# Loading V through the sync queue with a cast on VectorE, and a four-slot ring of one-quad output stores

A Trainium2 kernel in Tile, reviewed for correctness before it was run.

## The reference

~~~python
import numpy as np
def setup_inputs():
    batch, n_heads, seq, head_dim = 8, 12, 1024, 64
    return {
        "attn_weights": np.random.randn(batch, n_heads, seq, seq).astype(np.float32),
        "v": np.random.randn(batch, n_heads, seq, head_dim).astype(np.float32),
    }
def reference(attn_weights: np.ndarray, v: np.ndarray) -> np.ndarray:
    return np.einsum('bhqs,bhsd->bhqd', attn_weights, v).astype(np.float32)
import numpy as _np_drawn
_drawn = setup_inputs
def setup_inputs():
    _np_drawn.random.seed(5946337)
    return _drawn()
~~~

## The kernel before

This version passed the check below.

~~~python
from contextlib import ExitStack
import concourse.bass as bass
import concourse.tile as tile
from concourse import bass_utils, mybir
from concourse.bass import ds, ts
from concourse._compat import with_exitstack
@with_exitstack
def kernel_body(
    ctx: ExitStack,
    tc: tile.TileContext,
    attn_weights: bass.AP,
    v: bass.AP,
    out: bass.AP,
):
    nc = tc.nc
    fp32 = mybir.dt.float32
    bf16 = mybir.dt.bfloat16
    PE, DVE, ACT = (getattr(mybir.EngineType, x) for x in ("PE", "DVE", "Activation"))
    B, H, Q, S = attn_weights.shape
    D = v.shape[-1]
    NH = B * H
    P = 128
    VH = 4
    VP = P // VH
    G = Q // VP // 2
    GH = G // 2
    HP = P // 2
    KW = S // (2 * P)
    SB = S // P
    VB = S // VP // SB
    NV = NH // VH
    NU = 2 * NV
    HELD_FROM = NV - 8
    BY_SYNC = NV - 4
    LOOPED = HELD_FROM
    NO = 8 + 2
    SMALL_AT = (33,)
    HALVED = NU - 2
    def slot(q):
        return q % 4 if q < LOOPED + 2 else q - LOOPED + 2
    attn_q = attn_weights.rearrange("b (hq four) (p r) s -> (b hq) (four p) (r s)", four=VH, p=VP)
    out_q = out.rearrange("b (hq four) (p r) d -> (b hq) (four p) (r d)", four=VH, p=VP)
    out_2 = out.rearrange("b h q d -> (b h) q d").rearrange(
        "(hq two four) (p r) d -> hq (four p) two (r d)", two=2, four=VH, p=VP
    )
    v_2 = v.rearrange("b h q d -> (b h) q d").rearrange(
        "(hq two four) (p r) d -> hq (four p) two (r d)", two=2, four=VH, p=VP
    )
    def on_dve(g):
        return g % 8 in (0, 2, 4, 5, 7)
    def count_of(g):
        return sum(on_dve(x) == on_dve(g) for x in range(g + 1))
    PER_DVE = sum(on_dve(g) for g in range(G))
    PER_ACT = G - PER_DVE
    with tc.tile_critical(no_gpsimd_drain=True):
        sem = tc.alloc_semaphore
        sb = lambda name, shape, dt: nc.alloc_sbuf_tensor(name, shape, dt).ap()
        ident = sb("ident", [P, P], fp32)
        spread = sb("spread", [P, VB, P], bf16)
        abf = [sb(f"abf{i}", [P, G, S], bf16) for i in range(2)]
        at = sb("at", [P, G, KW, P, 2], bf16)
        vr = sb("vr", [P, 2, VB, SB * D], bf16)
        vbf = sb("vbf", [P, SB, VH, D], bf16)
        ot = sb("ot", [P, GH, P], fp32)
        osb = sb("osb", [P, NO, 2 * G, D], fp32)
        v32 = osb[:, ds(NO - 2, 2)].rearrange("p n r d -> p (n r d)")
        small = sb("small", [16, 2, 16, 16], fp32)
        bank = [nc.alloc_psum_tensor(f"bank{i}", [P, 512], fp32).ap() for i in range(8)]
        pt = [b.rearrange("p (k j) -> p k j", k=KW) for b in bank[:4]]
        po = bank[4:6]
        px = bank[6:8]
        s_abf = [sem(f"s_abf{i}") for i in range(2)]
        s_second = {n: sem(f"s_second{n}") for n in range(HALVED, NU)}
        s_v0, s_v = sem("s_v0"), sem("s_v")
        s_osb = [sem(f"s_osb{i}") for i in range(2)]
        s_held, s_end, s_small = sem("s_held"), sem("s_end"), sem("s_small")
        s_t = {True: sem("s_t_dve"), False: sem("s_t_act")}
        s_sp = [sem("s_sp_dve"), sem("s_sp_act")]
        s_m = [sem("s_m_dve"), sem("s_m_act")]
        s_back = sem("s_back")
        s_cp = [sem(f"s_cp{g}") for g in range(G - 4)]
        s_last = [sem("s_last_dve"), sem("s_last_act")]
        s_ot = [sem(f"s_ot{h}") for h in range(2)]
        s_vbf = [sem(f"s_vbf{h}") for h in range(2)]
        s_out, s_fin = sem("s_out"), [sem("s_fin0"), sem("s_fin1")]
        s_memset, s_const, s_vr = sem("s_memset"), sem("s_const"), sem("s_vr")
        s_half, s_free = sem("s_half"), sem("s_free")
        pe = nc.tensor
        def transpose_g(a, g, n):
            if g >= 4:
                pe.wait_ge(s_cp[g - 4], n)
            words = a[:, g].bitcast(fp32).rearrange("p (c k) -> p k c", k=KW)
            for k in range(KW):
                last = pe.matmul(
                    out=pt[g % 4][:, k],
                    lhsT=words[:, k],
                    rhs=ident,
                    is_transpose=True,
                    start=(k == 0),
                    stop=(k == KW - 1),
                )
            last.then_inc(s_t[on_dve(g)])
        def spread_v(two, banks):
            for h, ps in enumerate(banks):
                rows = ds(h * VP, VP)
                for b in range(VB):
                    last = pe.matmul(
                        out=ps,
                        lhsT=spread[rows, b],
                        rhs=vr[rows, two, b],
                        start=(b == 0),
                        stop=(b == VB - 1),
                    )
                last.then_inc(s_sp[h % 2])
        def transpose_back(parts=((0, 4, px[0]), (4, 4, px[1]))):
            for j0, jn, ps in parts:
                for j in range(jn):
                    last = pe.matmul(
                        out=ps[:, ds(j * P, P)],
                        lhsT=ot[:, j0 + j],
                        rhs=ident,
                        is_transpose=True,
                        start=(j == 0),
                        stop=(j == jn - 1),
                    )
                last.then_inc(s_back)
        def multiply(outs, h, half):
            n = 0
            for kw in range(KW):
                for par in range(2):
                    last = pe.matmul(
                        out=outs,
                        lhsT=vbf[:, 2 * kw + par, h],
                        rhs=at[:, ds(half * GH, GH), kw, ds(h * VP, VP), par],
                        start=(n == 0),
                        stop=(n == SB - 1),
                    )
                    n += 1
            return last
        def wait_both(s, n):
            for x in s:
                pe.wait_ge(x, n)
        def pe_unit(i, n, loaded, it):
            pe.wait_ge(*loaded)
            for g in range(G):
                if g == GH:
                    pe.wait_ge(s_half, n)
                transpose_g(abf[i], g, n)
            wait_both(s_ot, n)
            if i == 0:
                pe.wait_ge(s_vr, it)
                odd = pe.snap((it - 1) % 2)
                with pe.If(odd > 0):
                    spread_v(1, po + px)
                with pe.Else():
                    spread_v(0, po + px)
                wait_both(s_vbf, it * 2)
            transpose_back()
            wait_both(s_last, n)
            for hp in range(2):
                for h in range(2):
                    for half in range(2):
                        outs = po[hp][ds(half * D, D), ds(h * GH * VP, GH * VP)]
                        last = multiply(outs, 2 * hp + h, half)
                last.then_inc(s_m[hp])
        pe.wait_ge(s_const, 1 + VH)
        with nc.Fori(1, NV + 1, 1, engines=(PE,)) as it:
            loaded = pe.snap(it * 16)
            second = pe.snap(it * 2)
            first = pe.snap(second - 1)
            pe_unit(0, first, (s_abf[0], loaded), it)
            pe_unit(1, second, (s_abf[1], loaded), it)
        wait_both(s_ot, NU + 1)
        transpose_back()
        def engine(dve):
            eng = nc.vector if dve else nc.scalar
            copy = nc.vector.tensor_copy if dve else nc.scalar.copy
            per = PER_DVE if dve else PER_ACT
            e = 0 if dve else 1
            def spread_copy(h, ps, count):
                eng.wait_ge(s_sp[e], count)
                copy(
                    out=vbf[:, :, h], in_=ps.rearrange("p (k d) -> p k d", k=SB)
                ).then_inc(s_vbf[e])
            def back_copy(rows, j0, jn, ps, count):
                eng.wait_ge(s_back, count)
                return copy(
                    out=rows.rearrange("p (half j) d -> p j half d", half=2)[:, ds(j0, jn)],
                    in_=ps[:, ds(0, jn * P)].rearrange("p (j half d) -> p j half d", half=2, d=D),
                )
            def rows_of(n):
                return osb[:, slot(n // 2), ds(n % 2 * G, G)]
            def back_copies(rows, count, free=None):
                if free is not None:
                    eng.wait_ge(s_free, free)
                for k in range(2):
                    last = back_copy(rows, 4 * k, 4, px[k], count + k + 1)
                last.then_inc(s_out)
            def copy_g(g, count):
                eng.wait_ge(s_t[dve], count)
                ins = copy(
                    out=at[:, g].rearrange("c k j two -> c (k j two)"),
                    in_=bank[g % 4].bitcast(bf16),
                )
                if g < G - 4:
                    ins.then_inc(s_cp[g])
                elif g == (G - 1 if dve else G - 2):
                    ins.then_inc(s_last[e])
            def product(count):
                eng.wait_ge(s_m[e], count)
                copy(
                    out=ot.rearrange("c j (h p) -> c h j p", h=VH)[:, ds(2 * e, 2)],
                    in_=po[e].rearrange("c (h j p) -> c h j p", h=2, j=GH),
                ).then_inc(s_ot[e])
            mine = [g for g in range(G) if on_dve(g) == dve]
            def unit(n, base, rows, free):
                of_t, of_sp, of_back, of_m = base
                for g in mine:
                    copy_g(g, of_t + (n * per + count_of(g)))
                if n % 2 == 0:
                    spread_copy(e, po[e], of_sp + (n + 1))
                    spread_copy(2 + e, px[e], of_sp + (n + 2))
                if not dve:
                    back_copies(rows, of_back + 2 * n, free)
                product(of_m + (n + 1))
            un, iters = (2, NV) if dve else (8, LOOPED // 4)
            with nc.Fori(1, iters + 1, 1, engines=(DVE if dve else ACT,)) as it:
                base = [eng.snap(it * (un * k) - un * k) for k in (per, 1, 2, 1)]
                of_free = None if dve else eng.snap(it * 2 - 1)
                for n in range(un):
                    rows = osb[:, (n - 1) // 2 % 4, ds((n - 1) % 2 * G, G)]
                    free = of_free + n // 4 if n in (1, 5) and not dve else None
                    unit(n, base, rows, free)
            for n in range(un * iters, NU):
                free = LOOPED // 2 + 1 if n == un * iters + 1 else None
                unit(n, (0, 0, 0, 0), rows_of(n - 1), free)
            k = 1 - e
            back_copy(rows_of(NU - 1), 4 * k, 4, px[k], 2 * NU + k + 1).then_inc(s_fin[k])
        nc.vector.memset(ident, 0.0).then_inc(s_memset)
        nc.vector.memset(spread, 0.0).then_inc(s_memset)
        for h in range(2):
            nc.vector.memset(ot[:, :, ds(h * HP, HP)], 0.0).then_inc(s_ot[h])
        nc.vector.wait_ge(s_v0, 16 * 4)
        nc.vector.tensor_copy(out=vr.rearrange("p two b x -> p (two b x)"), in_=v32).then_inc(s_vr, 2)
        engine(True)
        engine(False)
        pool = nc.gpsimd
        def load_attn(n):
            pieces = [(0, G)] if n < HALVED else [(0, GH), (GH, GH)]
            for g0, gn in pieces:
                pool.dma_start(
                    out=abf[n % 2][:, ds(g0, gn)].rearrange("p g s -> p (g s)"),
                    in_=attn_q[n // 2][:, ds((n % 2 * G + g0) * S, gn * S)],
                ).then_inc(s_abf[n % 2] if g0 == 0 else s_second[n], 16)
        def load_v(iv):
            pool.dma_start(
                out=vr.rearrange("p two b x -> p two (b x)"), in_=v_2[iv]
            ).then_inc(s_v, 16)
        def store(q, fours, eng, done):
            eng.wait_ge(s_out, 2 * (q + fours) + 1)
            at_slot = osb[:, ds(slot(q), fours)].rearrange("p n r d -> p n (r d)")
            eng.dma_start(
                out=out_2[q // 2] if fours == 2 else out_q[q],
                in_=at_slot if fours == 2 else at_slot[:, 0],
                **({"single_packet": True} if eng is pool else {}),
            ).then_inc(done, 16)
        def store_2(q):
            store(q, 2, pool, s_osb[q // 2 % 2] if q < HELD_FROM else s_held)
        load_attn(0)
        load_attn(1)
        pool.wait_ge(s_memset, 2)
        pool.affine_select(
            out=ident,
            in_=ident,
            compare_op=mybir.AluOpType.not_equal,
            fill=1.0,
            base=0,
            pattern=[[-1, P]],
            channel_multiplier=1,
        ).then_inc(s_const)
        for h in range(VH):
            pool.wait_ge(s_const, h + 1)
            pool.affine_select(
                out=spread[ds(h * VP, VP)],
                in_=spread[ds(h * VP, VP)],
                compare_op=mybir.AluOpType.not_equal,
                fill=1.0,
                base=0,
                pattern=[[1, VB], [-1, P]],
                channel_multiplier=VB,
            ).then_inc(s_const)
        for n in range(NU - 2):
            q, i = n // 2, n % 2
            if i == 0 and q % 2 == 1 and q + 1 < NV:
                for s in s_sp:
                    pool.wait_ge(s, 2 * q + 2)
                load_v((q + 1) // 2)
            pool.wait_ge(s_t[True], (n + 1) * PER_DVE)
            load_attn(n + 2)
            if i == 0 and q % 2 == 0 and 0 < q <= HELD_FROM:
                store_2(q - 2)
        for q in range(HELD_FROM, BY_SYNC, 2):
            store_2(q)
        pool.drain()
        v32_2 = v32.rearrange("p (two x) -> p two x", two=2)
        for two, p0, pn in ((0, 0, P), (1, 0, 96), (1, 96, 22), (1, 118, 10)):
            nc.sync.dma_start(
                out=v32_2[ds(p0, pn), two], in_=v_2[0][ds(p0, pn), two]
            ).then_inc(s_v0, 16)
        nc.sync.sem_inc(s_free, 2)
        nc.sync.wait_ge(s_const, 1 + VH)
        for n in range(-2, NU - 2):
            if n + 2 < HALVED:
                nc.sync.wait_ge(s_abf[n % 2], 16 * ((n + 2) // 2 + 1))
            else:
                nc.sync.wait_ge(s_second[n + 2], 16)
            nc.sync.sem_inc(s_half)
            if n in SMALL_AT:
                for k in range(1, 16):
                    nc.sync.dma_start(
                        out=small[0:k, SMALL_AT.index(n), k, 0 : k + 1], in_=ident[0:k, 0 : k + 1]
                    ).then_inc(s_small, 16)
            if n >= 0 and n % 2 == 0:
                q = n // 2
                if q % 2 == 1 and q + 1 < NV:
                    nc.sync.wait_ge(s_v, 16 * ((q + 1) // 2))
                    nc.sync.sem_inc(s_vr, 2)
                if q % 2 == 1 and 1 < q <= HELD_FROM:
                    nc.sync.wait_ge(s_osb[(q - 3) // 2 % 2], 16 * ((q - 3) // 4 + 1))
                    nc.sync.sem_inc(s_free)
        store(NV - 4, 2, nc.sync, s_end)
        store(NV - 2, 1, nc.sync, s_end)
        rows = osb[:, slot(NV - 1)].rearrange("p (u half j) d -> p u half j d", u=2, half=2)
        outs = out_q[NV - 1].rearrange("p (u half j d) -> p u half j d", u=2, half=2, j=GH)
        nc.sync.wait_ge(s_out, NU)
        nc.sync.dma_start(out=outs[:, 0], in_=rows[:, 0]).then_inc(s_end, 16)
        for k in range(2):
            nc.sync.wait_ge(s_fin[k], 1)
            js = ds(4 * k, 4)
            nc.sync.dma_start(out=outs[:, 1, :, js], in_=rows[:, 1, :, js]).then_inc(s_end, 16)
        for k in range(2):
            nc.sync.wait_ge(s_osb[k], 16 * (HELD_FROM // 4))
        nc.sync.wait_ge(s_held, 16 * (BY_SYNC - HELD_FROM) // 2)
        nc.sync.wait_ge(s_end, 16 * 5)
        nc.sync.wait_ge(s_small, 16 * 15 * len(SMALL_AT))
_INS = ['attn_weights', 'v']
_OUTS = [((8, 12, 1024, 64), 'float32')]
def kernel(**inputs):
    import numpy as _np
    import concourse.bacc as _bacc
    import concourse.tile as _tile
    from concourse import mybir as _mybir
    from concourse.bass_utils import run_bass_kernel_spmd as _run
    nc = _bacc.Bacc("TRN2", target_bir_lowering=False, num_devices=1)
    arrays, args = {}, []
    for name in _INS:
        a = _np.ascontiguousarray(inputs[name])
        if a.dtype.kind in "iu":
            a = a.astype(_np.int64)
        arrays[f"in_{name}_dram"] = a
        args.append(nc.dram_tensor(f"in_{name}_dram", a.shape, _mybir.dt.from_np(a.dtype), kind="ExternalInput").ap())
    for i, (shape, dtype) in enumerate(_OUTS):
        dt = _mybir.dt.from_np(_np.dtype(dtype))
        args.append(nc.dram_tensor(f"out_{i}_dram", shape, dt, kind="ExternalOutput").ap())
    with _tile.TileContext(nc) as tc:
        kernel_body(tc, *args)
    r = _run(nc, [arrays], core_ids=[0])
    got = tuple(r.results[0][f"out_{i}_dram"] for i in range(len(_OUTS)))
    return got[0]
~~~

## The change

The change takes the V loads and most output stores off the GpSimd queue, so that queue mainly streams attention weights. V now arrives as fp32 on the sync queue, one quad of heads at a time, in a two-slot staging area inside the unused tail of `osb`. VectorE casts each quad to bf16 into `vr`. The first sixteen quads are stored singly by the sync engine through a ring of four `osb` slots with one semaphore each, and ScalarE is released slot by slot through `s_free`.

~~~diff
--- before.py
+++ after.py
@@ -32,21 +32,20 @@
     NU = 2 * NV
     HELD_FROM = NV - 8
     BY_SYNC = NV - 4
     LOOPED = HELD_FROM
+    RING = 4
     NO = 8 + 2
-    SMALL_AT = (33,)
+    SMALL_AT = (HELD_FROM,)
     HALVED = NU - 2
     def slot(q):
         return q % 4 if q < LOOPED + 2 else q - LOOPED + 2
     attn_q = attn_weights.rearrange("b (hq four) (p r) s -> (b hq) (four p) (r s)", four=VH, p=VP)
     out_q = out.rearrange("b (hq four) (p r) d -> (b hq) (four p) (r d)", four=VH, p=VP)
     out_2 = out.rearrange("b h q d -> (b h) q d").rearrange(
         "(hq two four) (p r) d -> hq (four p) two (r d)", two=2, four=VH, p=VP
     )
-    v_2 = v.rearrange("b h q d -> (b h) q d").rearrange(
-        "(hq two four) (p r) d -> hq (four p) two (r d)", two=2, four=VH, p=VP
-    )
+    v_q = v.rearrange("b (hq four) (p r) d -> (b hq) (four p) (r d)", four=VH, p=VP)
     def on_dve(g):
         return g % 8 in (0, 2, 4, 5, 7)
     def count_of(g):
         return sum(on_dve(x) == on_dve(g) for x in range(g + 1))
@@ -62,18 +61,18 @@
         vr = sb("vr", [P, 2, VB, SB * D], bf16)
         vbf = sb("vbf", [P, SB, VH, D], bf16)
         ot = sb("ot", [P, GH, P], fp32)
         osb = sb("osb", [P, NO, 2 * G, D], fp32)
-        v32 = osb[:, ds(NO - 2, 2)].rearrange("p n r d -> p (n r d)")
+        v32 = osb[:, ds(NO - 2, 2)].rearrange("p n r d -> p n (r d)")
         small = sb("small", [16, 2, 16, 16], fp32)
         bank = [nc.alloc_psum_tensor(f"bank{i}", [P, 512], fp32).ap() for i in range(8)]
         pt = [b.rearrange("p (k j) -> p k j", k=KW) for b in bank[:4]]
         po = bank[4:6]
         px = bank[6:8]
         s_abf = [sem(f"s_abf{i}") for i in range(2)]
         s_second = {n: sem(f"s_second{n}") for n in range(HALVED, NU)}
-        s_v0, s_v = sem("s_v0"), sem("s_v")
-        s_osb = [sem(f"s_osb{i}") for i in range(2)]
+        s_v0, s_v = [sem(f"s_v0_{i}") for i in range(2)], [sem(f"s_v_{i}") for i in range(2)]
+        s_osb = [sem(f"s_osb{i}") for i in range(RING)]
         s_held, s_end, s_small = sem("s_held"), sem("s_end"), sem("s_small")
         s_t = {True: sem("s_t_dve"), False: sem("s_t_act")}
         s_sp = [sem("s_sp_dve"), sem("s_sp_act")]
         s_m = [sem("s_m_dve"), sem("s_m_act")]
@@ -212,37 +211,47 @@
                     out=ot.rearrange("c j (h p) -> c h j p", h=VH)[:, ds(2 * e, 2)],
                     in_=po[e].rearrange("c (h j p) -> c h j p", h=2, j=GH),
                 ).then_inc(s_ot[e])
             mine = [g for g in range(G) if on_dve(g) == dve]
-            def unit(n, base, rows, free):
+            def cast_v(two):
+                return nc.vector.tensor_copy(
+                    out=vr[:, two].rearrange("p b x -> p (b x)"), in_=v32[:, two]
+                ).then_inc(s_vr)
+            def unit(n, base, rows, free, of_v=None):
                 of_t, of_sp, of_back, of_m = base
                 for g in mine:
                     copy_g(g, of_t + (n * per + count_of(g)))
                 if n % 2 == 0:
                     spread_copy(e, po[e], of_sp + (n + 1))
                     spread_copy(2 + e, px[e], of_sp + (n + 2))
                 if not dve:
                     back_copies(rows, of_back + 2 * n, free)
+                if of_v is not None and n % 2 == 1:
+                    eng.wait_ge(s_v[n // 2], of_v)
+                    cast_v(n // 2)
                 product(of_m + (n + 1))
-            un, iters = (2, NV) if dve else (8, LOOPED // 4)
+            if dve:
+                for two, count in ((0, 1), (1, 3)):
+                    nc.vector.wait_ge(s_v0[two], 16 * count)
+                    cast_v(two)
+            un, iters = (4, NV // 2 - 1) if dve else (2 * RING, LOOPED // RING)
             with nc.Fori(1, iters + 1, 1, engines=(DVE if dve else ACT,)) as it:
                 base = [eng.snap(it * (un * k) - un * k) for k in (per, 1, 2, 1)]
-                of_free = None if dve else eng.snap(it * 2 - 1)
+                of_free = None if dve else eng.snap(it * RING - (RING - 1))
+                of_v = eng.snap(it * 16) if dve else None
                 for n in range(un):
                     rows = osb[:, (n - 1) // 2 % 4, ds((n - 1) % 2 * G, G)]
-                    free = of_free + n // 4 if n in (1, 5) and not dve else None
-                    unit(n, base, rows, free)
+                    free = of_free + n // 2 if n % 2 == 1 and not dve else None
+                    unit(n, base, rows, free, of_v)
             for n in range(un * iters, NU):
-                free = LOOPED // 2 + 1 if n == un * iters + 1 else None
+                free = n // 2 + 1 if n in (2 * LOOPED + 1, 2 * LOOPED + 3) else None
                 unit(n, (0, 0, 0, 0), rows_of(n - 1), free)
             k = 1 - e
             back_copy(rows_of(NU - 1), 4 * k, 4, px[k], 2 * NU + k + 1).then_inc(s_fin[k])
         nc.vector.memset(ident, 0.0).then_inc(s_memset)
         nc.vector.memset(spread, 0.0).then_inc(s_memset)
         for h in range(2):
             nc.vector.memset(ot[:, :, ds(h * HP, HP)], 0.0).then_inc(s_ot[h])
-        nc.vector.wait_ge(s_v0, 16 * 4)
-        nc.vector.tensor_copy(out=vr.rearrange("p two b x -> p (two b x)"), in_=v32).then_inc(s_vr, 2)
         engine(True)
         engine(False)
         pool = nc.gpsimd
         def load_attn(n):
@@ -251,22 +260,16 @@
                 pool.dma_start(
                     out=abf[n % 2][:, ds(g0, gn)].rearrange("p g s -> p (g s)"),
                     in_=attn_q[n // 2][:, ds((n % 2 * G + g0) * S, gn * S)],
                 ).then_inc(s_abf[n % 2] if g0 == 0 else s_second[n], 16)
-        def load_v(iv):
-            pool.dma_start(
-                out=vr.rearrange("p two b x -> p two (b x)"), in_=v_2[iv]
-            ).then_inc(s_v, 16)
         def store(q, fours, eng, done):
             eng.wait_ge(s_out, 2 * (q + fours) + 1)
             at_slot = osb[:, ds(slot(q), fours)].rearrange("p n r d -> p n (r d)")
             eng.dma_start(
                 out=out_2[q // 2] if fours == 2 else out_q[q],
                 in_=at_slot if fours == 2 else at_slot[:, 0],
                 **({"single_packet": True} if eng is pool else {}),
             ).then_inc(done, 16)
-        def store_2(q):
-            store(q, 2, pool, s_osb[q // 2 % 2] if q < HELD_FROM else s_held)
         load_attn(0)
         load_attn(1)
         pool.wait_ge(s_memset, 2)
         pool.affine_select(
@@ -289,46 +292,41 @@
                 pattern=[[1, VB], [-1, P]],
                 channel_multiplier=VB,
             ).then_inc(s_const)
         for n in range(NU - 2):
-            q, i = n // 2, n % 2
-            if i == 0 and q % 2 == 1 and q + 1 < NV:
-                for s in s_sp:
-                    pool.wait_ge(s, 2 * q + 2)
-                load_v((q + 1) // 2)
             pool.wait_ge(s_t[True], (n + 1) * PER_DVE)
             load_attn(n + 2)
-            if i == 0 and q % 2 == 0 and 0 < q <= HELD_FROM:
-                store_2(q - 2)
         for q in range(HELD_FROM, BY_SYNC, 2):
-            store_2(q)
+            store(q, 2, pool, s_held)
         pool.drain()
-        v32_2 = v32.rearrange("p (two x) -> p two x", two=2)
         for two, p0, pn in ((0, 0, P), (1, 0, 96), (1, 96, 22), (1, 118, 10)):
-            nc.sync.dma_start(
-                out=v32_2[ds(p0, pn), two], in_=v_2[0][ds(p0, pn), two]
-            ).then_inc(s_v0, 16)
-        nc.sync.sem_inc(s_free, 2)
+            nc.sync.dma_start(out=v32[ds(p0, pn), two], in_=v_q[two][ds(p0, pn)]).then_inc(
+                s_v0[two], 16
+            )
+        nc.sync.sem_inc(s_half, HALVED)
+        nc.sync.sem_inc(s_free, RING)
         nc.sync.wait_ge(s_const, 1 + VH)
-        for n in range(-2, NU - 2):
-            if n + 2 < HALVED:
-                nc.sync.wait_ge(s_abf[n % 2], 16 * ((n + 2) // 2 + 1))
-            else:
-                nc.sync.wait_ge(s_second[n + 2], 16)
-            nc.sync.sem_inc(s_half)
-            if n in SMALL_AT:
+        def load_v(q):
+            nc.sync.wait_ge(s_vr, q - 1)
+            nc.sync.dma_start(out=v32[:, q % 2], in_=v_q[q]).then_inc(s_v[q % 2], 16)
+        load_v(2)
+        load_v(3)
+        for q in range(BY_SYNC):
+            if q + 4 < NV:
+                load_v(q + 4)
+            if q < HELD_FROM:
+                store(q, 1, nc.sync, s_osb[q % RING])
+            if 0 <= q - 2 < HELD_FROM + 2 - RING:
+                nc.sync.wait_ge(s_osb[(q - 2) % RING], 16 * ((q - 2) // RING + 1))
+                nc.sync.sem_inc(s_free)
+            if q in SMALL_AT:
                 for k in range(1, 16):
                     nc.sync.dma_start(
-                        out=small[0:k, SMALL_AT.index(n), k, 0 : k + 1], in_=ident[0:k, 0 : k + 1]
+                        out=small[0:k, SMALL_AT.index(q), k, 0 : k + 1], in_=ident[0:k, 0 : k + 1]
                     ).then_inc(s_small, 16)
-            if n >= 0 and n % 2 == 0:
-                q = n // 2
-                if q % 2 == 1 and q + 1 < NV:
-                    nc.sync.wait_ge(s_v, 16 * ((q + 1) // 2))
-                    nc.sync.sem_inc(s_vr, 2)
-                if q % 2 == 1 and 1 < q <= HELD_FROM:
-                    nc.sync.wait_ge(s_osb[(q - 3) // 2 % 2], 16 * ((q - 3) // 4 + 1))
-                    nc.sync.sem_inc(s_free)
+        for n in range(HALVED, NU):
+            nc.sync.wait_ge(s_second[n], 16)
+            nc.sync.sem_inc(s_half)
         store(NV - 4, 2, nc.sync, s_end)
         store(NV - 2, 1, nc.sync, s_end)
         rows = osb[:, slot(NV - 1)].rearrange("p (u half j) d -> p u half j d", u=2, half=2)
         outs = out_q[NV - 1].rearrange("p (u half j d) -> p u half j d", u=2, half=2, j=GH)
@@ -337,10 +335,10 @@
         for k in range(2):
             nc.sync.wait_ge(s_fin[k], 1)
             js = ds(4 * k, 4)
             nc.sync.dma_start(out=outs[:, 1, :, js], in_=rows[:, 1, :, js]).then_inc(s_end, 16)
-        for k in range(2):
-            nc.sync.wait_ge(s_osb[k], 16 * (HELD_FROM // 4))
+        for k in range(RING):
+            nc.sync.wait_ge(s_osb[k], 16 * (HELD_FROM // RING))
         nc.sync.wait_ge(s_held, 16 * (BY_SYNC - HELD_FROM) // 2)
         nc.sync.wait_ge(s_end, 16 * 5)
         nc.sync.wait_ge(s_small, 16 * 15 * len(SMALL_AT))
 _INS = ['attn_weights', 'v']
~~~

## The check

The check is the build for the chip, then a run in the instruction-level simulator with its race detector on. The run must end, and the outputs must be finite and agree with the reference within bounds. The ways it can end:

A. it passes
B. a data race: two accesses to the same memory (SBUF, PSUM or DRAM) that nothing orders, a PSUM bank conflict among them
C. a semaphore race: a wait that different increments can meet, or an increment or clear that is not ordered with a wait and can change what the wait sees
D. deadlock or hang: instructions wait on each other for ever, whether the build finds the cycle, the simulator stops, or the run times out
E. NaN or inf turns up in an output or on the way
F. wrong values: finite, but they differ from the reference by more than the check allows
G. a read of memory that was never written or still holds another tile's data, or an access out of bounds
H. the build refuses the kernel: no space, an operand or instruction that the hardware rules do not allow, or a check of the builder such as low-precision accumulation
I. the chip stops the program with an error

## The review, before the run

Numbers: NV = 24 quads, NU = 48 units, G = 16, HELD_FROM = 16, BY_SYNC = 20, HALVED = 46, RING = 4.

**V staging shape (least trusted).** The patched definition reads `v32 = osb[:, ds(NO - 2, 2)].rearrange("p n r d -> p (n r d)")`. That is a two-dimensional view, [128, 4096]. The old code matched it: it cast `v32` whole and split it for the DMAs with `v32.rearrange("p (two x) -> p two x", two=2)`. That split is deleted.

Every new use indexes dim 1 as the quad: `in_=v32[:, two]`, `out=v32[ds(p0, pn), two]`, `out=v32[:, q % 2]`. On the flat view, `two` picks one fp32 column, so each operand has one element per partition.
- `cast_v` writes `vr[:, two].rearrange("p b x -> p (b x)")`, which is 4·512 = 2048 elements per partition, from an input with one.
- The loads pair `v_q[two][ds(p0, pn)]`, [pn, 2048], with a destination of pn elements.

These shapes cannot agree, so the builder should stop at the first `cast_v`, which is emitted before the sync DMAs. The new code needs `p n (r d)`. The diff lists this line as changed although its text equals the old one, which leaves some doubt about what was meant.

The rest is checked as if `v32` were [128, 2, 2048].

**V pipeline.** `load_v(q)` waits `s_vr >= q - 1`, so cast q-2 has emptied the slot. VectorE casts quads 2·it and 2·it+1 at n = 1 and n = 3, waiting `s_v[n // 2]` for 16·it. Eleven trips cover quads 2 to 23, so `s_vr` ends at 24, and PE waits `it` up to 24. Each `s_v` semaphore has one load in flight. Safe.

**`vr` reuse.** The cast of q+2 runs in unit 2q+1, after the `s_t` waits for that unit's transposes. PE issues those after quad q's `spread_v` and completes in order. Safe.

**`v32` against output slots 8 and 9.** ScalarE first writes slot 8 in unit 45 and slot 9 in unit 47. By then PE has waited `s_vr` for 23 and 24, and ScalarE has waited on the spreads that follow. Safe.

**Output ring.** Unit 2q+1 waits `s_free >= q + 1`; the tail waits are 17 and 18 at units 33 and 35. Sync gives 4, then 14 increments for q = 2 to 15, total 18. `store(q)` waits `s_out >= 2q + 3`, reached after ScalarE's unit 2q+2, which copies the quad's last rows. Store q is awaited at trip q+2, before store q+4 uses the same semaphore. The final counts of 64 per semaphore match four stores each.

**Progress.** Sync trip q needs cast q+2 (unit 2q+1) and, for q < 16, ScalarE unit 2q+2. ScalarE unit 2q+1 needs only sync trip q-2. No cycle.

**`s_half`.** The 46 granted at once are sound because `s_abf` covers whole loads below unit 46. The last two follow `s_second`, after a sync loop that needs nothing past unit 39.

**Tail.** `s_held` is 32, `s_end` is 5·16 and `s_small` is 15·16; all match. The small DMAs write disjoint rows and follow `s_const`.

**Loop bases.** VectorE runs 4·11 = 44 units plus units 44 to 47, ScalarE 8·4 = 32 plus 32 to 47. The `s_t`, `s_sp` and `s_m` counts follow from `un * k`.

**Layout and numerics.** `v_q` addresses the same heads as the old `v_2`. The sync load is fp32 to fp32, as the Trainium skill's DMA page requires of hardware-generated DMAs, and the bf16 rounding moves to VectorE.

The schedule holds; the staging view does not match its uses.

Chances: A 14%, B 2%, C 1%, D 2%, E 1%, F 1%, G 2%, H 76%, I 1%.
Forecast: H

## The result

The version passed the check. It also gave the right result on a Trainium2 chip.

## An earlier try

An earlier version of this change failed with a semaphore race:

~~~text
SemaphoreRace: DVE (I-437) waits for semaphore $104 s_v0 >= 16, which can be met by SP (I-1503) (incremented it to 16) and also by SP (I-1506) (incremented it to 64): on hardware the wait may pass after either.
~~~

From that version to this one:

~~~diff
--- before.py
+++ after.py
@@ -70,7 +70,7 @@
         px = bank[6:8]
         s_abf = [sem(f"s_abf{i}") for i in range(2)]
         s_second = {n: sem(f"s_second{n}") for n in range(HALVED, NU)}
-        s_v0, s_v = sem("s_v0"), [sem(f"s_v_half{i}") for i in range(2)]
+        s_v0, s_v = [sem(f"s_v0_{i}") for i in range(2)], [sem(f"s_v_{i}") for i in range(2)]
         s_osb = [sem(f"s_osb{i}") for i in range(RING)]
         s_held, s_end, s_small = sem("s_held"), sem("s_end"), sem("s_small")
         s_t = {True: sem("s_t_dve"), False: sem("s_t_act")}
@@ -230,8 +230,8 @@
                     cast_v(n // 2)
                 product(of_m + (n + 1))
             if dve:
-                for two, count in ((0, 1), (1, 4)):
-                    nc.vector.wait_ge(s_v0, 16 * count)
+                for two, count in ((0, 1), (1, 3)):
+                    nc.vector.wait_ge(s_v0[two], 16 * count)
                     cast_v(two)
             un, iters = (4, NV // 2 - 1) if dve else (2 * RING, LOOPED // RING)
             with nc.Fori(1, iters + 1, 1, engines=(DVE if dve else ACT,)) as it:
@@ -300,7 +300,7 @@
         pool.drain()
         for two, p0, pn in ((0, 0, P), (1, 0, 96), (1, 96, 22), (1, 118, 10)):
             nc.sync.dma_start(out=v32[ds(p0, pn), two], in_=v_q[two][ds(p0, pn)]).then_inc(
-                s_v0, 16
+                s_v0[two], 16
             )
         nc.sync.sem_inc(s_half, HALVED)
         nc.sync.sem_inc(s_free, RING)
~~~

## Why

The pass covers the build, the simulator with its race detector, and the values. The chip run agrees.

**First V loads: the earlier try decides.** That version put all four opening DMAs on one `s_v0` and waited for 16, then 64. The tool named two DMAs that could meet the first wait: one increment "to 16" and one "to 64". The Trainium skill's page on DMA bandwidth and descriptors gives the reason: a semaphore shared by DMAs in flight can be filled by a later one's completions.

Now quad 0 has one DMA on `s_v0[0]`, awaited at 16, and quad 1 has three on `s_v0[1]`, awaited at 48. Each wait asks for the whole total of its own semaphore.

**Staging view.** `v32[:, two]` feeds a cast of 2048 elements per partition. The added line is `v32 = osb[:, ds(NO - 2, 2)].rearrange("p n r d -> p n (r d)")`, which keeps the quad as a dimension of its own: [128, 2, 2048]. The old flat view would give one column per index; it was not run with these uses.

**Later V loads.** `nc.sync.wait_ge(s_vr, q - 1)` holds load q until cast q-2 has read the slot. VectorE then waits `s_v[n // 2]` for 16·it, and each of these semaphores has one load in flight. Casts 0 to 23 bring `s_vr` to 24, the last value PE waits for. A wait of `q - 2` would let load q overwrite a quad that may not have been cast (not run).

**`vr`.** Quad q+2 is cast in unit 2q+1, after that unit's `copy_g` calls. Their `s_t` waits follow PE work issued after quad q's `spread_v`. A cast placed before unit 2q's spread would race with PE's reads (not run).

**Output ring.** ScalarE's unit 2q+1 waits `s_free >= q + 1`. Sync grants `RING` = 4, then one per completed store, for stores 0 to 13, which makes 18. The tail waits are 17 and 18. Each store q of these is awaited at sync trip q+2, before any store q+4 reuses its semaphore; stores 14 and 15 are awaited at the end, and all four semaphores end at 64. Granting 5 at the start would let quad 4 overwrite slot 0 before store 0 was known to be done (not run).

**Slots 8 and 9.** They hold V until casts 22 and 23, in VectorE's units 41 and 43. ScalarE writes them first in units 45 and 47, after spreads that PE issued behind `s_vr` of 23 and 24.

**`s_half`.** The 46 early grants are safe because `load_attn` sends whole loads on `s_abf` below `HALVED`. Only the last two units need `s_second`, and sync waits for each before its increment.

**Not settled.** No run leaves out any one of these waits, and the earlier try differs only in how `s_v0` is shared and in the names of `s_v`, so the other orderings rest on the code and a clean race detector. Nothing shows whether the change is faster.

## On a chip

A simulator pass alone leaves open the order in which real DMAs finish; the Trainium skill's DMA page says the engines of one transfer finish independently. Here one chip run also gave the right result, and nothing shown says how it behaves over repeated runs.

## The review in hindsight

The forecast was H and the kernel passed. The step that went wrong is the quotation of the patched `v32` line, which led to "That is a two-dimensional view, [128, 4096]". The added line in the diff ends in "p n r d -> p n (r d)"; the review quoted the removed line in its place and built its case on it, giving H 76%.

It noticed the contrary sign itself: the diff lists the line as changed "although its text equals the old one". A diff pairs a removed and an added line because they differ, so that reading deserved more suspicion than it got. Three uses in the same change, `v32[:, two]`, `v32[ds(p0, pn), two]` and `v32[:, q % 2]`, together with the deleted `v32_2` split, all call for a three-dimensional view. The review even wrote the form they need, `p n (r d)`.

The printed diff settles it: the removed line has the flat form and the added line has the three-dimensional one, so the line was misread. The pass agrees.

The remaining checks, made as if `v32` were [128, 2, 2048], agree with the pass: the V pipeline, ring counts, `s_half` and the reuse of slots 8 and 9. The review did not discuss the split of `s_v0`, which the earlier try shows to be the place where the change had failed.

## What to carry to other kernels

When several DMAs in flight together feed one consumer in stages, give each stage its own semaphore and wait for its full total; the earlier try shows a partial wait on a shared semaphore refused as a race. When loads or stores move to another queue, recount every grant and wait over all trips, including the ones before the loop and after it. When one line of a diff seems to contradict every use of its name, check the reading of that line before resting a verdict on it.
